# Two-layer block with differential attention, SSD, local attention and gated merging

A Trainium2 kernel in Tile, and a series of changes to it. Each change is traced through the code, then its result is given.

`build` runs `DEPTH` = 2 layers over 640 tokens, held feature-major as tiles of `NT` columns and mostly worked in two halves of 320. Each projection in `feat` takes weights and activations already split into F32R high and low parts and accumulates three products per feature block in one of the three `mm` banks, which an `evac` function then empties. Each `diff_attn` query tile builds two score maps in a three-bank `s` tile, turns them into one weight map in `soft` on the Vector and Scalar engines, and transposes the result for the value product. Gate logits and partial merges pass through the DRAM tiles `thd` and `accd`. Tile's semaphores and pool slots order the engines and the DMAs.

## The inputs

The reference program's inputs, by name, type and shape:

~~~text
x_prompt: float32 [1, 128, 1024]
x_sample: float32 [1, 512, 1024]
cache_diff_k: float32 [1, 2, 256, 4, 128]
cache_diff_v: float32 [1, 2, 256, 4, 128]
cache_na_k: float32 [1, 2, 256, 8, 64]
cache_na_v: float32 [1, 2, 256, 8, 64]
state_ssd: float32 [1, 2, 2, 8, 64, 64]
c: float32 [1, 1024]
c_ctx: float32 [1024]
norm_g: float32 [2, 1024]
w_ada: float32 [2, 1024, 3072]
b_ada: float32 [2, 3072]
w_in: float32 [2, 1024, 8464]
lam_q1: float32 [2, 64]
lam_k1: float32 [2, 64]
lam_q2: float32 [2, 64]
lam_k2: float32 [2, 64]
diff_subln_g: float32 [2, 128]
conv_w: float32 [2, 5, 768]
conv_b: float32 [2, 768]
dt_bias: float32 [2, 2, 8]
a_log: float32 [2, 2, 8]
d_skip: float32 [2, 2, 8]
ssd_norm_g: float32 [2, 512]
na_rpb: float32 [2, 8, 15, 31]
w_br_a: float32 [2, 512, 1024]
w_br_b: float32 [2, 512, 1024]
w_br_c: float32 [2, 512, 1024]
w_out: float32 [2, 1024, 1024]
final_g: float32 [1024]
~~~

## The kernel

This version passes the check below. Parts that the changes do not touch are left out, as marked.

~~~python
from contextlib import ExitStack
from itertools import chain
import math
import numpy as np
import concourse.bass as bass
import concourse.tile as tile
from concourse import mybir
F32 = mybir.dt.float32
F32R = mybir.dt.float32r
AF = mybir.ActivationFunctionType
ALU = mybir.AluOpType
AX = mybir.AxisListType
PSUM = bass.MemoryType.PSUM
DRAM = bass.MemoryType.DRAM
DEPTH = 2
NT = 640
EPS = 1e-6
NEG = -1e30
SWAP = [(i + 16) % 32 for i in range(32)]
CA_Q, CA_K, CA_V, CA_G = 0, 512, 1024, 1536
CB_Z, CB_X, CB_DT = 2048, 2560, 3328
CC_Q, CC_K, CC_V, CC_G = 3344, 3856, 4368, 4880
C_M = 5392
FEAT = [c + 128 * i for c, n in ((CB_X, 6), (CA_K, 4), (CA_Q, 4), (CA_G, 4), (CC_V, 4), (CC_K, 4), (CC_Q, 4), (CC_G, 4), (C_M, 24))
        for i in range(n)]
FEAT_AT = {c: i for i, c in enumerate(FEAT)}
L1 = (0,)
LA = ((), (1, 2), (3, 4), (5, 6, 7))
LC = ((0,), (1,), (2,), (3, 4, 5, 6, 7))
MA = ((), (0,), (1,), (2, 3))
M_ID, M_TF, M_TB, M_LE, M_GE, M_ONE = range(6)
def host_layout(inp):
    f = np.float32
    a = {}
    A = np.ascontiguousarray
    x = np.concatenate([inp["x_prompt"][0], inp["x_sample"][0]], axis=0)
    a["x"] = A(x.T.reshape(8, 128, NT))
    w = np.asarray(inp["w_in"]).reshape(DEPTH, 8, 128, -1)
    a["w_feat"] = A(np.stack([w[:, :, :, c:c + 128] for c in FEAT], axis=1).transpose(0, 1, 3, 2, 4))
# ... lines 40 to 94 left out
OUTS = {
# ... lines 96 to 102 left out
class Net:
    def __init__(self, nc, tc, a, o, dump=None):
        self.nc, self.tc, self.a, self.o = nc, tc, a, o
        self.dump = dump or (lambda *_: None)
    def pool(self, name, bufs=1, side="right", space=None):
        kw = dict(name=name, bufs=bufs, reuse_waits="tile")
        if space is None:
            kw["side"] = side
        else:
            kw["space"] = space
        return self.tc.tile_pool(**kw)
    def dma(self, out, in_):
        self.nc.sync.dma_start(out=out, in_=in_)
    def weights(self, src, k, n):
        nc = self.nc
        view = lambda t: t[:, 0:k * n].rearrange("p (k n) -> p k n", k=k)
        raw = view(self.wraw.tile([128, 1056], F32, tag="raw", name="raw"))
        self.dma(raw, src)
        hi = view(self.whi.tile([128, 1056], F32R, tag="hi", name="hi"))
        lo = view(self.wlo.tile([128, 1056], F32R, tag="lo", name="lo"))
# ... lines 123 to 126 left out
    def w_part(self, l, m, part):
        return self.weights(self.a["w_feat"][l, m, :, 4 * part:4 * part + 4], 4, 128)
    def w_in(self, l, c):
        return self.weights(self.a["w_feat"][l, FEAT_AT[c]], 8, 128)
    def bank(self):
        return self.mm.tile([128, 512], F32, tag="mm", name="mm")
    def feat(self, w, rhs, evac, m=0, halves=(0, 1), part=None):
        nc = self.nc
        if part is not None:
            rhs = rhs[4 * part:4 * part + 4]
        K = len(rhs)
        for half in halves:
            ps = self.bank()[:, 0:320]
            for k in range(K):
                wh, wl = (t[:, k, m * 128:(m + 1) * 128] for t in w)
                rh, rl = (t[:, half * 320:(half + 1) * 320] for t in rhs[k])
                for n, (s, r) in enumerate(((wh, rh), (wh, rl), (wl, rh))):
                    nc.tensor.matmul(ps, lhsT=s, rhs=r, start=(k == 0 and n == 0), stop=(k == K - 1 and n == 2))
            evac(half, ps)
    def tok(self, w, t, n):
        nc = self.nc
        ps = self.bank()[:, 0:n]
        for k in range(8):
            hi, lo = w[k // 4]
            th, tl = (x[:, t * 128:(t + 1) * 128] for x in self.h[k])
            wh, wl = hi[:, k % 4, 0:n], lo[:, k % 4, 0:n]
            for q, (s, r) in enumerate(((th, wh), (th, wl), (tl, wh))):
                nc.tensor.matmul(ps, lhsT=s, rhs=r, start=(k == 0 and q == 0), stop=(k == 7 and q == 2))
        return ps
    def rstd(self, pool, ps, scale, n, eps_scale=1.0):
        nc = self.nc
        v = pool.tile([128, n], F32, tag=f"rv{n}", name="rv")
        nc.vector.tensor_scalar(out=v, in0=ps, scalar1=scale, scalar2=EPS, op0=ALU.mult, op1=ALU.add)
        r = pool.tile([128, n], F32, tag=f"rs{n}", name="rs")
        nc.gpsimd.tensor_tensor(out=r, in0=v, in1=self.mhalf[:, 0:n], op=ALU.pow)
        return r
    def diag(self, d, r):
        for t in range(5):
            self.nc.vector.tensor_scalar(out=d[:, t * 128:(t + 1) * 128], in0=self.ident, scalar1=r[:, t:t + 1],
                                         scalar2=None, op0=ALU.mult)
    def colsum(self, ps, sq, n0):
        for t in range(5):
            self.nc.tensor.matmul(ps[:, n0 + t:n0 + t + 1], lhsT=sq[:, t * 128:(t + 1) * 128], rhs=self.ones[:, 0:1],
                                  start=True, stop=True)
    def load(self, names):
        for k in names:
            self.sm[k] = self.const.tile(list(self.a[k].shape), F32, name=k)
            self.dma(self.sm[k], self.a[k])
    def load_first(self):
        nc, a, c = self.nc, self.a, self.const
# ... lines 177 to 179 left out
        cc = self.sm["cc"]
        self.ident = self.masks[:, M_ID, :]
        self.ones = self.masks[:, M_ONE, :]
        self.mhalf = c.tile([128, 8], F32, name="mhalf")
        nc.vector.memset(self.mhalf, -0.5)
        self.sc = c.tile([128, 8, 32], F32, name="sc")
        nc.vector.memset(self.sc, 0.0)
        th = c.tile([128, 8, 2], F32, name="cth")
        nc.scalar.activation(th, cc, AF.Tanh, scale=0.5)
        nc.vector.tensor_scalar(out=th, in0=th, scalar1=0.5, scalar2=0.5, op0=ALU.mult, op1=ALU.add)
        nc.vector.tensor_tensor(out=self.sc[:, :, 0:2], in0=th, in1=cc, op=ALU.mult)
    def load_rest(self):
        nc, c = self.nc, self.const
        self.load(["conv_w", "conv_b", "dt_bias", "a_log", "d_skip", "lam", "subln", "ssd_g", "final_g", "rope"])
        self.rope = self.sm["rope"]
        self.trir = c.tile([128, 2, 128], F32R, name="trir")
        nc.vector.tensor_copy(self.trir, self.masks[:, M_TF:M_TB + 1, :])
    def ada_part(self, src, bias, dst, raws, p, pp):
        nc = self.nc
        ps = pp.tile([128, 512], F32, tag="ada", name="ada")[:, 0:256]
        for k in range(8):
            raw = raws()
            self.dma(raw.rearrange("p (s n) -> p s n", s=src(k).shape[1]), src(k))
            for g in range(4):
                nc.tensor.matmul(ps[32 * g:32 * g + 32, :], lhsT=self.sc[:, k, :], rhs=raw[:, 256 * g:256 * g + 256],
                                 start=(k == 0), stop=(k == 7))
            yield
        sb = p.tile([128, 256], F32, tag="asb", name="asb", bufs=1)
        nc.scalar.activation(sb, ps, AF.Copy)
        pt = pp.tile([128, 512], F32, tag="ada", name="adat").rearrange("p (b n) -> p b n", b=4)
        for b in range(2):
            nc.tensor.transpose(pt[:, b, :], sb[:, b * 128:(b + 1) * 128], self.ident)
        nc.vector.tensor_tensor(out=dst.rearrange("p (g b) e -> p b g e", b=2),
                                in0=pt[:, 0:2, :].rearrange("p b (g c) -> p b g c", g=4)[:, :, :, 0:2],
                                in1=bias.rearrange("p (g b) -> p b g", b=2).unsqueeze(3).to_broadcast([128, 2, 4, 2]), op=ALU.add)
    def ada(self, l, out, raws, p, pp):
        nc = self.nc
        for c in range(2):
            t = self.const.tile([128, 2, 4, 2], F32, name=f"ss{l}{c}")
            bias = p.tile([128, 8], F32, tag="ab", name="ab", bufs=1)
            nc.vector.tensor_copy(bias.rearrange("p (s b) -> p s b", s=2),
                                  self.sm["b_ada"][:, l, 0:16].rearrange("p (s c b) -> p s c b", s=2, c=2)[:, :, c])
            yield from self.ada_part(
                lambda k: self.a["w_ada"][l, 0:2, k, :, 512 * c:512 * c + 512].rearrange("s p n -> p s n"), bias,
                t.rearrange("p s b e -> p (s b) e"), raws, p, pp)
            ng = self.sm["norm_g"][:, l, 4 * c:4 * c + 4].unsqueeze(2).to_broadcast([128, 4, 2])
            nc.vector.scalar_tensor_tensor(out=t[:, 1], in0=t[:, 1], scalar=1.0, in1=ng, op0=ALU.add, op1=ALU.mult)
            out.append(t)
    def ada_gate(self, l, out, raws, p, pp):
        g = self.const.tile([128, 8, 2], F32, name=f"gate{l}")
        yield from self.ada_part(lambda k: self.a["w_ada"][l, 2, k].rearrange("p (s n) -> p s n", s=2),
                                 self.sm["b_ada"][:, l, 16:24], g, raws, p, pp)
        self.nc.vector.tensor_scalar(out=g, in0=g, scalar1=0.5, scalar2=None, op0=ALU.mult)
        out.append(g)
    def rms_x(self, x, half, pool, pp):
# ... lines 235 to 237 left out
        acc = pool.tile([128, 320], F32, tag="acc", name="acc", bufs=2)
        nc.scalar.activation(acc, x[0][:, h], AF.Square)
        for k in range(1, 8):
            sq = pool.tile([128, 320], F32, tag="sq", name="sq", bufs=2)
# ... lines 242 to 244 left out
        ps = pp.tile([128, 512], F32, tag="ms", name="ms", bufs=1)
        v = pool.tile([128, 3], F32, tag="v", name="v", bufs=2)
        r = pool.tile([128, 3], F32, tag="r", name="r", bufs=2)
# ... lines 248 to 251 left out
        rb = pp.tile([128, 512], F32, tag="rb", name="rb", bufs=2)[:, 0:320]
        d = pool.tile([128, 320], F32, tag="d", name="d", bufs=2)
# ... lines 254 to 259 left out
    def norm(self, l, x, half, ss, p, pp):
        self.norm_part(l, x, half, ss, self.rms_x(x, half, p, pp), range(8), p)
    def norm_part(self, l, x, half, ss, rb, ks, p):
        nc = self.nc
        h = slice(half * 320, half * 320 + 320)
        for k in ks:
            t = p.tile([128, 320], F32, tag="t", name="t", bufs=4)
# ... lines 267 to 273 left out
    def gate_in(self, l, c, p):
        nc = self.nc
        th = p.tile([128, NT], F32, tag="gate", name="gate")
        def evac(half, ps):
            t = th[:, half * 320:half * 320 + 320]
            nc.scalar.activation(t, ps, AF.Tanh, scale=0.5)
            nc.vector.scalar_tensor_tensor(out=t, in0=t, scalar=1.0, in1=ps, op0=ALU.add, op1=ALU.mult)
        self.feat(self.w_in(l, c), self.h, evac)
        return th
    def put_y(self, m, y):
        nc = self.nc
        hi, lo = self.y[m]
        nc.scalar.activation(hi, y, AF.Copy)
        nc.vector.tensor_tensor(out=lo, in0=y, in1=hi, op=ALU.subtract)
    def diff_v(self, l, hp, p):
        nc, a, o = self.nc, self.a, self.o
        vh = p.tile([128, 6, 256], F32R, tag="vh", name="vh")
        vl = p.tile([128, 6, 256], F32R, tag="vl", name="vl")
        vx = p.tile([128, 256], F32, tag="vx", name="vx")
        vr = p.tile([128, 2, 256], F32, tag="vr", name="vr")
        self.dma(vr, a["cvd"][l, :, :, hp * 256:(hp + 1) * 256])
        nc.scalar.activation(vh[:, 4:6, :], vr, AF.Copy)
        nc.vector.tensor_tensor(out=vl[:, 4:6, :], in0=vr, in1=vh[:, 4:6, :], op=ALU.subtract)
        w = [self.weights(a["w_v"][l, hp, i], 4, 256) for i in range(2)]
        for t in range(5):
            ps = self.tok(w, t, 256)
            if t == 0:
                nc.scalar.activation(vx, ps, AF.Copy)
                self.dma(o["nvd"][l, :, hp * 256:(hp + 1) * 256], vx)
            else:
                nc.scalar.activation(vh[:, t - 1, :], ps, AF.Copy)
                nc.vector.tensor_tensor(out=vl[:, t - 1, :], in0=ps, in1=vh[:, t - 1, :], op=ALU.subtract)
        return vh, vl, vx
    def diff_prep(self, l, p, cp):
        nc = self.nc
        lam_init = 0.8 - 0.6 * math.exp(-0.3 * l)
        lm = p.tile([128, 8], F32, name="lm")
        lt = p.tile([128, 2, 64], F32, name="lt")
# ... lines 312 to 317 left out
        sg = cp.tile([128, 1], F32, tag="sg", name="sg")
# ... lines 319 to 321 left out
    def lat_part(self, half):
        return (slice(128, 320), slice(0, 192)) if half == 0 else (slice(0, 320), slice(192, 512))
    def rope_in(self, l, c, out, ctx, p):
        nc = self.nc
        def evac(half, ps):
            s, d = self.lat_part(half)
            n = d.stop - d.start
            if half == 0:
                nc.scalar.activation(ctx, ps[:, 0:128], AF.Copy)
            sh = p.tile([128, 320], F32, tag="sh", name="sh", bufs=2)[:, 0:n]
            nc.vector.tensor_tensor(out=out[:, d], in0=ps[:, s], in1=self.rope[:, 0, d], op=ALU.mult)
            nc.vector.stream_shuffle(sh, ps[:, s], mask=SWAP)
            nc.gpsimd.tensor_tensor(out=sh, in0=sh, in1=self.rope[:, 1, d], op=ALU.mult)
            nc.vector.tensor_tensor(out=out[:, d], in0=out[:, d], in1=sh, op=ALU.add)
        self.feat(self.w_in(l, c), self.h, evac)
    def diff_kq(self, l, h, p):
        nc, a, o = self.nc, self.a, self.o
        half = (slice(0, 64), slice(64, 128))
        ks = [p.tile([128, 768], F32R, tag=f"ks{m}", name="ks", bufs=2) for m in range(2)]
        qh = [p.tile([128, 512], F32R, tag=f"qh{m}", name="qh", bufs=2) for m in range(2)]
        ql = [p.tile([128, 512], F32R, tag=f"ql{m}", name="ql", bufs=2) for m in range(2)]
        kx = p.tile([128, 128], F32, tag="kx", name="kx", bufs=2)
        qx = p.tile([128, 128], F32, tag="qx", name="qx", bufs=2)
        kr = p.tile([128, 768], F32, tag="kr", name="kr")
        self.dma(kr[:, 512:768], a["ckd"][l, h])
        self.rope_in(l, CA_K + 128 * h, kr[:, 0:512], kx, p)
        self.dma(o["nkd"][l, h], kx)
        for m in range(2):
            own, other = half[m], half[1 - m]
            nc.scalar.activation(ks[m][own, :], kr[own, :], AF.Copy)
            nc.vector.tensor_tensor(out=ks[m][other, :], in0=kr[own, :], in1=ks[m][own, :], op=ALU.subtract)
        qr = p.tile([128, 512], F32, tag="qr", name="qr")
        self.rope_in(l, CA_Q + 128 * h, qr, qx, p)
        for m in range(2):
            qd = p.tile([128, 512], F32, tag="qd", name="qd", bufs=2)
            self.dma(qd[half[0], :], qr[half[m], :])
            self.dma(qd[half[1], :], qr[half[m], :])
            nc.scalar.activation(qh[m], qd, AF.Copy)
            nc.vector.tensor_tensor(out=ql[m], in0=qd, in1=qh[m], op=ALU.subtract)
        return ks, qh, ql, kx, qx
    def diff_attn(self, l, h, v, kq, nlam, p, cp, ps, pp, after_ctx):
        nc = self.nc
        half = (slice(0, 64), slice(64, 128))
        j = h % 2
        vh, vl, vx = v
        ks, qh, ql, kx, qx = kq
        of = cp.tile([128, NT], F32, tag="of", name="of", bufs=4)
        zz = cp.tile([128, 5, 2], F32, tag="zz", name="zz", bufs=2)
        def soft(s, n, t):
            st = p.tile([128, 4], F32, tag="st", name="st", bufs=3)
            e = [p.tile([128, 768], F32, tag=f"e{m}", name="e", bufs=1)[:, 0:n] for m in range(2)]
            nc.vector.tensor_reduce(out=st[:, 0:2], in_=s, axis=AX.X, op=ALU.max)
            nc.vector.tensor_scalar(out=st[:, 0:2], in0=st[:, 0:2], scalar1=-0.125, scalar2=None, op0=ALU.mult)
            for m in range(2):
                nc.scalar.activation(e[m], s[:, m], AF.Exp, bias=st[:, m:m + 1], scale=0.125, accum_out=zz[:, t, m:m + 1])
            nc.vector.reciprocal(st[:, 2:3], zz[:, t, 1:2])
            nc.vector.tensor_scalar(out=st[:, 3:4], in0=st[:, 2:3], scalar1=zz[:, t, 0:1], scalar2=nlam, op0=ALU.mult,
                                    op1=ALU.mult)
            nc.vector.scalar_tensor_tensor(out=e[0], in0=e[1], scalar=st[:, 3:4], in1=e[0], op0=ALU.mult, op1=ALU.add)
            return e[0]
        def bank3():
            return ps.tile([128, 1536], F32, tag="s", name="s")
# ... lines 384 to 387 left out
        pt = pp.tile([128, 4, 128], F32, tag="t", name="t")
        nc.tensor.transpose(pt[:, 0, :], e, self.ident)
        px = p.tile([128, 128], F32, tag="px", name="px")
        nc.scalar.activation(px, pt[:, 0, :], AF.Copy)
        ov = pp.tile([128, 512], F32, tag="o", name="o")
        nc.tensor.matmul(ov[:, 0:128], lhsT=vx[:, j * 128:(j + 1) * 128], rhs=px, start=True, stop=True)
        nc.scalar.activation(of[:, 0:128], ov[:, 0:128], AF.Copy)
        after_ctx()
        for qp in range(2):
            ph = p.tile([128, 6, 256], F32R, tag="ph", name="ph")
            pl = p.tile([128, 6, 256], F32R, tag="pl", name="pl")
            for qi in range(2):
                qt = 2 * qp + qi
                s = bank3()
                qs = slice(qt * 128, (qt + 1) * 128)
                for m in range(2):
                    c0 = (512, 0)[m]
                    for i, q in enumerate((qh[m], ql[m])):
                        nc.tensor.matmul(s[:, m * 768 + c0:m * 768 + c0 + 256], lhsT=q[:, qs], rhs=ks[m][:, c0:c0 + 256],
                                         start=(i == 0), stop=(i == 1))
                for m in range(2):
                    c0 = (0, 256)[m]
                    nc.tensor.matmul(s[:, m * 768 + c0:m * 768 + c0 + 512], lhsT=qh[m][:, qs], rhs=ks[m][:, c0:c0 + 512],
                                     start=True, stop=False)
                for m in range(2):
                    c0 = (0, 256)[m]
                    nc.tensor.matmul(s[:, m * 768 + c0:m * 768 + c0 + 512], lhsT=ql[m][half[m], qs],
                                     rhs=ks[m][half[m], c0:c0 + 512], start=False, stop=True)
                e = soft(s.rearrange("p (m n) -> p m n", m=2), 768, 1 + qt)
                for b in range(2):
                    pt = pp.tile([128, 4, 128], F32, tag="t", name="t")
                    for i in range(3):
                        kt = 3 * b + i
                        nc.tensor.transpose(pt[:, i, :], e[:, kt * 128:(kt + 1) * 128], self.ident)
                    dst = (slice(None), slice(3 * b, 3 * b + 3), slice(qi * 128, qi * 128 + 128))
                    nc.scalar.activation(ph[dst], pt[:, 0:3, :], AF.Copy)
                    nc.vector.tensor_tensor(out=pl[dst], in0=pt[:, 0:3, :], in1=ph[dst], op=ALU.subtract)
            ov = pp.tile([128, 512], F32, tag="o", name="o")
            for kt in range(6):
                sv = slice(j * 128, (j + 1) * 128)
                for n, (x, q) in enumerate(((vh, ph), (vh, pl), (vl, ph))):
                    nc.tensor.matmul(ov[:, 0:256], lhsT=x[:, kt, sv], rhs=q[:, kt, :], start=(kt == 0 and n == 0),
                                     stop=(kt == 5 and n == 2))
            nc.scalar.activation(of[:, 128 + qp * 256:384 + qp * 256], ov[:, 0:256], AF.Copy)
        return of, zz
    def diff_norm(self, att, cp, pp):
        nc = self.nc
        of, zz = att
        sq = cp.tile([128, NT], F32, tag="diag", name="sq")
        nc.scalar.activation(sq, of, AF.Square)
        ov = pp.tile([128, 512], F32, tag="o", name="o")
        self.colsum(ov, sq, 0)
        rz = cp.tile([128, 5], F32, tag="rz", name="rz")
        nc.vector.reciprocal(rz, zz[:, :, 0])
        ms = cp.tile([128, 5], F32, tag="ms", name="ms")
        nc.vector.tensor_tensor(out=ms, in0=ov[:, 0:5], in1=rz, op=ALU.mult)
        nc.vector.tensor_tensor(out=ms, in0=ms, in1=rz, op=ALU.mult)
        r = self.rstd(cp, ms, 1.0 / 128, 5)
        nc.vector.tensor_tensor(out=r, in0=r, in1=rz, op=ALU.mult)
        d = cp.tile([128, NT], F32, tag="diag", name="diag")
        self.diag(d, r)
        return d
    def diff_out(self, l, h, att, d, g, sg, pp):
        nc = self.nc
        of, zz = att
        for half in range(2):
            ps = pp.tile([128, 512], F32, tag="o", name="o")[:, 0:320]
            nc.tensor.matmul(ps, lhsT=self.ones, rhs=d[:, half * 320:(half + 1) * 320], start=True, stop=True)
            t = of[:, half * 320:half * 320 + 320]
            nc.vector.scalar_tensor_tensor(out=t, in0=t, scalar=sg, in1=ps, op0=ALU.mult, op1=ALU.mult)
        nc.gpsimd.tensor_tensor(out=of, in0=of, in1=g, op=ALU.mult)
        self.dump(f"ya{l}_{h}", of)
        self.put_y(h, of)
    def ssd(self, l):
        nc, a, o, sm = self.nc, self.a, self.o, self.sm
        with ExitStack() as es:
            p = es.enter_context(self.pool("ssd"))
            pa = es.enter_context(self.pool("ps_a", space=PSUM))
            def bank(tag, bufs=1):
                return pa.tile([128, 512], F32, tag=tag, name=tag, bufs=bufs)
            cw = p.tile([128, 6, 5], F32, name="cw")
            cb = p.tile([128, 6], F32, name="cb")
            nc.vector.tensor_scalar(out=cw, in0=sm["conv_w"][:, l], scalar1=0.5, scalar2=None, op0=ALU.mult)
            nc.vector.tensor_scalar(out=cb, in0=sm["conv_b"][:, l], scalar1=0.5, scalar2=None, op0=ALU.mult)
            gz = p.tile([128, 4], F32, name="gz")
            nc.vector.tensor_scalar(out=gz, in0=sm["ssd_g"][:, l], scalar1=0.5, scalar2=None, op0=ALU.mult)
            ds = p.tile([128, 8], F32, name="ds")
            nc.vector.tensor_tensor(out=ds, in0=sm["d_skip"][:, l, 0:8], in1=sm["d_skip"][:, l, 8:16], op=ALU.add)
            xt = p.tile([128, 5, 512], F32, name="xt")
            bt = p.tile([128, 5, 128], F32, name="bt")
            bf = p.tile([128, NT], F32, name="bf")
            cf = p.tile([128, NT], F32, name="cf")
            sz = p.tile([128, 5, 512], F32, name="sz")
            dt = p.tile([128, 5, 16], F32, name="dt")
            with self.pool("conv") as q:
                pads = [None] * 4
                def xbc(m, half, w):
                    if half == 0:
                        pad = pads[m % 4] = self.stage.tile([128, 648], F32, tag=("th", "ac")[m % 2], name="pad")
# ... lines 487 to 489 left out
                    def evac_sum(half, ps):
                        t = self.pre[m]
                        for s, d in ((((0, 128), (2, 130)), ((128, 320), (134, 326))) if half == 0 else (((0, 320), (326, 646)),)):
                            nc.vector.tensor_tensor(out=pad[:, d[0]:d[1]], in0=ps[:, s[0]:s[1]],
                                                    in1=t[:, 320 * half + s[0]:320 * half + s[1]], op=ALU.add)
                    def evac(half, ps):
                        if half == 0:
                            nc.scalar.activation(pad[:, 2:130], ps[:, 0:128], AF.Copy)
                            nc.scalar.activation(pad[:, 134:326], ps[:, 128:320], AF.Copy)
                        else:
                            nc.scalar.activation(pad[:, 326:646], ps, AF.Copy)
# ... lines 501 to 508 left out
                for m in range(6):
# ... lines 510 to 516 left out
                    if m < 4:
                        v = q.tile([128, NT], F32, tag="v", name="v", bufs=2)
# ... lines 519 to 527 left out
                    th = q.tile([128, NT], F32, tag="cth", name="cth", bufs=2)
# ... lines 529 to 551 left out
            ab = p.tile([128, 5, 16], F32, name="ab")
            nc.vector.scalar_tensor_tensor(out=ab, in0=dt, scalar=-1.0, in1=dt, op0=ALU.mult, op1=ALU.max)
            nc.scalar.activation(ab, ab, AF.Exp, scale=-1.0)
            sr = p.tile([128, 5, 16], F32, name="sr")
# ... lines 556 to 558 left out
            s2 = p.tile([128, 5, 16], F32, name="s2")
# ... lines 560 to 567 left out
            aa = p.tile([128, 16], F32, name="aa")
            nc.scalar.activation(aa, sm["a_log"][:, l], AF.Exp)
            la = p.tile([128, 5, 16], F32, name="la")
            nc.vector.scalar_tensor_tensor(out=la, in0=dt, scalar=-1.0, in1=aa.unsqueeze(1).to_broadcast([128, 5, 16]),
                                           op0=ALU.mult, op1=ALU.mult)
            lh = p.tile([128, 5, 16], F32R, name="lh")
            ll = p.tile([128, 5, 16], F32R, name="ll")
# ... lines 575 to 581 left out
            ex = p.tile([128, 6, 5, 8], F32, name="ex")
            nc.scalar.activation(ex.rearrange("p a b c -> p (a b c)"), dps[:, 0:240], AF.Exp)
            wd = p.tile([128, 2, 5, 8], F32, name="wd")
            for d in range(2):
                nc.vector.tensor_tensor(out=wd[:, d], in0=ex[:, d], in1=dt[:, :, d * 8:d * 8 + 8], op=ALU.mult)
            dd = p.tile([128, 2, 5, 4], F32, name="dd")
            nc.vector.tensor_copy(dd[0:64], ex[0:64, 4:6, :, 0:4])
            nc.vector.tensor_copy(dd[64:128], ex[64:128, 4:6, :, 4:8])
            hs = p.tile([128, 4, 2, 256], F32, name="hs")
            self.dma(hs[:, 0, 0, :], a["st"][l, :, 0, :])
            self.dma(hs[:, 3, 1, :], a["st"][l, :, 1, :])
            def states(c, d):
                xw = p.tile([128, 8, 64], F32, tag="xw", name="xw", bufs=2)
# ... lines 595 to 601 left out
            for d in range(2):
                s = states(0, d)
                so = p.tile([128, 256], F32, tag="so", name="so")
# ... lines 605 to 617 left out
            for c in range(5):
                tk = slice(c * 128, (c + 1) * 128)
                cps = pa.tile([128, 2, 512], F32, tag="w", name="w")
# ... lines 621 to 623 left out
                cbf = p.tile([128, 2, 128], F32, tag="cbf", name="cbf")
                cbb = p.tile([128, 2, 128], F32, tag="cbb", name="cbb")
# ... lines 626 to 630 left out
                for g in range(2):
                    sg = bank("g")
                    for d in range(2):
                        for i, src in enumerate((lh, ll)):
                            rh = p.tile([128, 4, 128], F32R, tag=f"rh{i}", name="rh", bufs=2)
# ... lines 636 to 644 left out
                    ee = p.tile([128, 4, 128], F32, tag="ee", name="ee", bufs=2)
                    nc.scalar.activation(ee.rearrange("p h n -> p (h n)"), sg, AF.Exp)
                    ma = p.tile([128, 4, 128], F32, tag="ma", name="ma", bufs=2)
# ... lines 648 to 657 left out
                ysb = p.tile([128, 512], F32, tag="ysb", name="ysb")
# ... lines 659 to 662 left out
                if c > 0:
                    yo = pa.tile([128, 2, 512], F32, tag="w", name="w")
# ... lines 665 to 667 left out
                    for d in range(2):
                        ty = p.tile([128, 2, 4, 64], F32, tag="ty", name="ty")
# ... lines 670 to 675 left out
                st = p.tile([128, 1], F32, tag="yst", name="yst", bufs=2)
                sq = p.tile([128, 512], F32, tag="ty", name="ysq")
# ... lines 678 to 683 left out
                yf = p.tile([128, 4, 128], F32, tag="yf", name="yf")
# ... lines 685 to 691 left out
    def na_vkq(self, l, hp, p, pp, after_v=lambda: None):
        nc, a, o = self.nc, self.a, self.o
        half = (slice(0, 64), slice(64, 128))
        bias = p.tile([128, 2, 3, 256], F32, tag="bias", name="bias", bufs=2)
        for r in range(8):
            self.dma(bias[16 * r:16 * r + 16].rearrange("p j v (k n) -> p (j v k) n", k=4),
                     a["rpb"][l, :, 2 * hp:2 * hp + 2, :, :, 7 - r:15 - r, :].rearrange("c j v k i n -> c (j v k) (i n)"))
        def rows(x):
            return slice(0, 3) if x == 0 else slice(3, 8)
        def by_block(dst, ps, x, scale=1.0):
            s, _ = self.lat_part(x)
            src = ps[:, s].rearrange("p (r b c) -> p b r c", b=8, c=8)
            d = dst.rearrange("p (b r c) -> p b r c", r=8, c=8)
            nc.scalar.activation(d[:, 1:8, rows(x)], src[:, 0:7], AF.Copy, scale=scale)
            nc.scalar.activation(d[:, 0, rows(x)], src[:, 7], AF.Copy, scale=scale)
        vx = p.tile([128, 128], F32, tag="vx", name="vx")
        vf = p.tile([128, 512], F32, tag="vf", name="vf")
        def evac_v(x, ps):
            if x == 0:
                nc.scalar.activation(vx, ps[:, 0:128], AF.Copy)
            by_block(vf, ps, x)
# ... lines 713 to 715 left out
        vs = p.tile([128, 6, 2, 2, 64], F32R, tag="vs", name="vs", bufs=2)
        vr = p.tile([128, 2, 2, 64], F32, tag="vr", name="vr")
# ... lines 718 to 720 left out
        pt = pp.tile([128, 4, 2, 64], F32, tag="t", name="t")
# ... lines 722 to 725 left out
        pt = pp.tile([128, 4, 128], F32, tag="t", name="t")
        nc.tensor.transpose(pt[:, 0, :], vx, self.ident)
        vt = p.tile([128, 128], F32, tag="vt", name="vt")
        nc.scalar.activation(vt, pt[:, 0, :], AF.Copy)
        kx = p.tile([128, 128], F32, tag="kx", name="kx")
        kf = p.tile([128, 768], F32, tag="kf", name="kf")
        self.dma(kf[:, 512:768], a["ckn"][l, hp])
        def evac_k(x, ps):
            if x == 0:
                nc.scalar.activation(kx, ps[:, 0:128], AF.Copy)
            by_block(kf[:, 0:512], ps, x)
        self.feat(self.w_in(l, CC_K + 128 * hp), self.h, evac_k)
        self.dma(o["nkn"][l, hp], kx)
        ks = [p.tile([128, 768], F32R, tag=f"ks{j}", name="ks") for j in range(2)]
# ... lines 740 to 743 left out
        qx = p.tile([128, 128], F32, tag="qx", name="qx")
        qf = p.tile([128, 512], F32, tag="qf", name="qf")
        def evac_q(x, ps):
            if x == 0:
                nc.scalar.activation(qx, ps[:, 0:128], AF.Copy, scale=0.125)
            s, _ = self.lat_part(x)
            nc.scalar.activation(qf.rearrange("p (i r c) -> p i r c", i=4, r=8)[:, :, rows(x)],
                                 ps[:, s].rearrange("p (r i c) -> p i r c", i=4, c=16), AF.Copy, scale=0.125)
        self.feat(self.w_in(l, CC_Q + 128 * hp), self.h, evac_q)
        qh, ql = [], []
        for j in range(2):
            qd = p.tile([128, 512], F32, tag="qd", name="qd")
            self.dma(qd[half[0], :], qf[half[j], :])
            self.dma(qd[half[1], :], qf[half[j], :])
            qh.append(p.tile([128, 512], F32R, tag=f"qh{j}", name="qh"))
            ql.append(p.tile([128, 512], F32R, tag=f"ql{j}", name="ql"))
# ... lines 760 to 762 left out
    def na_ctx(self, vkq, y, p, ps, pp):
# ... lines 764 to 766 left out
        st = p.tile([128, 8], F32, tag="st", name="st", bufs=3)
        e = p.tile([128, 512], F32, tag="e", name="e", bufs=2)[:, 0:256].rearrange("p (j n) -> p j n", j=2)
        for j in range(2):
            s = ps.tile([128, 512], F32, tag="s", name="s", bufs=2)[:, 0:128]
# ... lines 771 to 776 left out
        pt = pp.tile([128, 4, 128], F32, tag="t", name="t")
        for j in range(2):
            nc.tensor.transpose(pt[:, j, :], e[:, j], self.ident)
        px = p.tile([128, 2, 128], F32, tag="px", name="px")
        nc.scalar.activation(px, pt[:, 0:2, :], AF.Copy)
        ov = pp.tile([128, 512], F32, tag="o", name="o")
# ... lines 783 to 785 left out
    def na_head(self, j, vkq, y, p, ps, pp):
# ... lines 787 to 789 left out
        ph = p.tile([128, 4, 4, 128], F32R, tag="ph", name="ph")
        pl = p.tile([128, 4, 4, 128], F32R, tag="pl", name="pl")
        for i in range(4):
            s = ps.tile([128, 512], F32, tag="s", name="s", bufs=2)
# ... lines 794 to 798 left out
            st = p.tile([128, 8], F32, tag="st", name="st", bufs=3)
            e = p.tile([128, 512], F32, tag="e", name="e", bufs=2)
# ... lines 801 to 810 left out
            pt = pp.tile([128, 4, 128], F32, tag="t", name="t")
# ... lines 812 to 815 left out
        ov = pp.tile([128, 512], F32, tag="o", name="o")
        def pv(t, out, sel, first=False, last=False):
            lw = vs[:, t, j].rearrange("p x e -> p (x e)")
            for x, q in enumerate((ph, pl)):
                nc.tensor.matmul(out, lhsT=lw, rhs=sel(q), start=(first and x == 0), stop=(last and x == 1))
# ... lines 821 to 825 left out
        pv(0, ov[:, 0:128], lambda q: q[:, 0, 0, :])
        pv(0, ov[:, 384:512], lambda q: q[:, 3, 1, :], last=True)
        t2 = p.tile([64, 512], F32, tag="t2", name="t2")
        nc.scalar.activation(t2, ov[64:128, :], AF.Copy)
        tiles = lambda v: v.rearrange("p (i r c) -> p i r c", i=4, r=8)
        nc.vector.tensor_tensor(out=y[half[j], 128:640].rearrange("p (r i c) -> p i r c", r=8, i=4), in0=tiles(ov[0:64, :]),
                                in1=tiles(t2), op=ALU.add)
    def na_out(self, l, hp, y, g):
        self.nc.vector.scalar_tensor_tensor(out=y, in0=y, scalar=0.5, in1=g, op0=ALU.mult, op1=ALU.mult)
        self.dump(f"yc{l}_{hp}", y)
    def logit(self, l, b, m):
        nc = self.nc
        th = self.stage.tile([128, NT], F32, tag="th", name="th")
        def evac(half, ps):
            nc.scalar.activation(th[:, half * 320:half * 320 + 320], ps, AF.Tanh, scale=0.5)
        self.feat(self.w_in(l, C_M + 1024 * b + 128 * m), self.h, evac)
        return th
    def merge(self, l, b, m, wb, accd, first=False, mg=None, thd=None):
        nc = self.nc
        if thd is None:
            th = self.logit(l, b, m)
        else:
            th = self.stage.tile([128, NT], F32, tag="th", name="th")
            self.dma(th, thd[m])
        if not first:
            ac = self.stage.tile([128, NT], F32, tag="ac", name="ac")
            self.dma(ac, accd[m])
        def evac(half, ps):
            s = slice(half * 320, half * 320 + 320)
            nc.vector.scalar_tensor_tensor(out=th[:, s], in0=th[:, s], scalar=1.0, in1=ps, op0=ALU.add, op1=ALU.mult)
        self.feat(wb, self.y, evac, m % 2)
        if not first:
            nc.vector.tensor_tensor(out=th, in0=th, in1=ac, op=ALU.add)
        if mg is None:
            self.dma(accd[m], th)
        else:
            self.dump(f"mg{l}_{m}", th)
            hi, lo = mg[m]
            nc.scalar.activation(hi, th, AF.Copy)
            nc.vector.tensor_tensor(out=lo, in0=th, in1=hi, op=ALU.subtract)
    def logits(self, l, b, ms):
        for m in ms:
            self.dma(self.thd[b, m], self.logit(l, b, m))
    def merges(self, l, b, mps, accd, spilled=(), **kw):
        for mp in mps:
            wb = self.weights(self.a["w_br"][l, b, mp], 4, 256)
            for j in range(2):
                m = 2 * mp + j
                self.merge(l, b, m, wb, accd, thd=self.thd[b] if m in spilled else None, **kw)
    def out_proj(self, l, mg, x, gate, half):
        nc, a = self.nc, self.a
        for m in range(8):
            def evac(_, ps):
                for e, s, d in (((0, slice(0, 128), slice(0, 128)), (1, slice(128, 320), slice(128, 320))) if half == 0
                                else ((1, slice(0, 320), slice(320, 640)),)):
                    nc.vector.scalar_tensor_tensor(out=x[m][:, d], in0=ps[:, s], scalar=gate[:, m, e:e + 1], in1=x[m][:, d],
                                                   op0=ALU.mult, op1=ALU.add)
            self.feat(self.weights(a["w_out"][l, m], 8, 128), mg, evac, halves=(half,))
    def build(self):
        nc, tc, a, o = self.nc, self.tc, self.a, self.o
        with ExitStack() as es:
            E = es.enter_context
# ... lines 888 to 892 left out
            ypool = E(self.pool("y", side="left"))
            self.stage = E(self.pool("stage", bufs=2, side="left"))
            self.mm = E(self.pool("mm", bufs=3, space=PSUM))
            dram = E(tc.tile_pool(name="dram", bufs=1, space=DRAM))
            self.h = [tuple(hpool.tile([128, NT], F32R, name=f"h{s}{k}") for s in "hl") for k in range(8)]
            self.y = [tuple(ypool.tile([128, NT], F32R, name=f"y{s}{k}") for s in "hl") for k in range(4)]
            xd = dram.tile([8, 128, NT], F32, name="xd")
            accd = dram.tile([8, 128, NT], F32, name="accd")
            self.thd = dram.tile([3, 8, 128, NT], F32, name="thd")
            src = a["x"]
            self.side = iter(())
            self.load_first()
            self.pre = None
            self.pre_end = ExitStack()
            pre = self.pre_end.enter_context(self.pool("pre", side="left"))
            with self.pool("x0") as xp, self.pool("aw0", bufs=9) as wp, self.pool("ps_a0", space=PSUM) as pp:
                x = [xp.tile([128, NT], F32, name=f"x{k}") for k in range(8)]
                for k in range(8):
                    self.dma(x[k], src[k])
                nxt = []
                ada = self.ada(0, nxt, lambda: wp.tile([128, 1024], F32, tag="aw", name="aw"), wp, pp)
                for _ in range(8):
                    next(ada)
                w = [self.w_part(0, m, 0) for m in range(2)]
                for _ in ada:
                    pass
                with self.pool("norm") as np_:
                    rb = [self.rms_x(x, half, np_, pp) for half in range(2)]
                    for half in range(2):
                        self.norm_part(0, x, half, nxt, rb[half], range(4), np_)
                    self.pre = []
                    for m in range(6):
                        t = pre.tile([128, NT], F32, name=f"pre{m}")
                        self.pre.append(t)
                        self.feat(w[m] if m < 2 else self.w_part(0, m, 0), self.h,
                                  lambda half, ps: nc.scalar.activation(t[:, half * 320:half * 320 + 320], ps, AF.Copy), part=0)
                        if m == 1:
                            for half in range(2):
                                self.norm_part(0, x, half, nxt, rb[half], range(4, 8), np_)
                self.load_rest()
            for l in range(DEPTH):
                with ExitStack() as ph:
                    with self.pool("dv") as vp:
# ... lines 936 to 941 left out
                        with self.pool("diff") as p, self.pool("ps_d", space=PSUM) as ps:
                            nlam, sg = self.diff_prep(l, p, cp)
                            kq = self.diff_kq(l, 0, p)
                            pend = []
                            for h in range(4):
                                att = self.diff_attn(l, h, v, kq, nlam, p, cp, ps, pp, lambda: pend and pend.pop()())
                                if h < 3:
                                    kq = self.diff_kq(l, h + 1, p)
                                if h == 0:
                                    self.merges(l, 1, range(4), accd, first=True, spilled=range(8))
                                g = self.gate_in(l, CA_G + 128 * h, cp)
                                self.logits(l, 0, LA[h])
                                if h == 1:
                                    v = self.diff_v(l, 1, vp)
                                d = self.diff_norm(att, cp, pp)
                                pend.append(lambda h=h, att=att, d=d, g=g: self.diff_out(l, h, att, d, g, sg, pp))
                    with self.pool("na") as p, self.pool("ps_n", space=PSUM) as ps:
                        ys, gate, nxt = [], [], []
                        raws = lambda: self.wraw.tile([128, 1056], F32, tag="raw", name="raw")[:, 0:1024]
                        self.side = chain(self.ada_gate(l, gate, raws, cp, ps),
                                          self.ada(l + 1, nxt, raws, cp, ps) if l + 1 < DEPTH else ())
                        vkq = self.na_vkq(l, 0, p, pp, lambda: pend and pend.pop()())
                        for hp in range(4):
                            y = cp.tile([128, NT], F32, tag="of", name="y", bufs=4)
                            ys.append(y)
                            self.na_ctx(vkq, y, p, ps, pp)
                            for j in range(2):
                                self.na_head(j, vkq, y, p, ps, pp)
                            if hp < 3:
                                vkq = self.na_vkq(l, hp + 1, p, pp)
                            self.merges(l, 0, MA[hp], accd, spilled=range(8))
                            g = self.gate_in(l, CC_G + 128 * hp, cp)
                            self.logits(l, 2, LC[hp])
                            self.na_out(l, hp, y, g)
                        for hp in range(4):
                            self.put_y(hp, ys[hp])
                        for _ in self.side:
                            pass
                with self.pool("tail") as tp, self.pool("ps_x", space=PSUM) as pp:
                    mg = [tuple(tp.tile([128, NT], F32R, name=f"mg{s}{k}") for s in "hl") for k in range(8)]
                    self.merges(l, 2, range(4), accd, mg=mg, spilled=range(8))
                    with self.pool("x") as xp, self.pool("norm") as np_:
                        x = [xp.tile([128, NT], F32, name=f"x{k}") for k in range(8)]
                        for k in range(8):
                            self.dma(x[k], src[k])
                        for half in range(2):
                            h = slice(half * 320, half * 320 + 320)
                            self.out_proj(l, mg, x, gate[0], half)
                            if l + 1 < DEPTH:
                                for k in range(8):
                                    self.dma(xd[k][:, h], x[k][:, h])
                                self.norm(l + 1, x, half, nxt, np_, pp)
                            else:
                                rb = self.rms_x(x, half, np_, pp)
                                for k in range(8):
# ... lines 997 to 1001 left out
def host_outputs(r):
    y = r["y"].reshape(1024, NT).T
    A = np.ascontiguousarray
    nkd = r["nkd"].transpose(0, 3, 1, 2)[None]
    nvd = r["nvd"].reshape(DEPTH, 128, 4, 128)[None]
    nkn = r["nkn"].transpose(0, 3, 1, 2).reshape(1, DEPTH, 128, 8, 64)
    nvn = r["nvn"].transpose(0, 3, 1, 2).reshape(1, DEPTH, 128, 8, 64)
    nst = r["nst"].reshape(DEPTH, 2, 64, 2, 4, 64).transpose(0, 3, 1, 4, 5, 2).reshape(1, DEPTH, 2, 8, 64, 64)
    return tuple(A(v) for v in (y[None, 0:128], y[None, 128:640], nkd, nvd, nkn, nvn, nst))
def kernel(**inputs):
# ... lines 1012 to 1015 left out
    a = {k: nc.dram_tensor("in_" + k, v.shape, mybir.dt.from_np(v.dtype), kind="ExternalInput").ap() for k, v in arrays.items()}
    o = {k: nc.dram_tensor("out_" + k, s, F32, kind="ExternalOutput").ap() for k, s in OUTS.items()}
# ... lines 1018 to 1022 left out
~~~

## The check

Each version is built for the chip and then run in the instruction-level simulator with its race detector on. The run must end, and the outputs must be finite and agree with the reference within bounds. A version can fail by a data race (a PSUM bank conflict among them), a semaphore race, a deadlock, NaN or inf, wrong values, a read of memory that it has not written, or a refusal by the build. The simulator fills memory that was never written with NaN and refuses most reads of bytes that still belong to an earlier tile. Tile gives a tile its slot at its first write; tiles of one tag take their slots in the order in which the code first writes them, while other ready work may be reordered; a deadlock over slots is found when the kernel is built.

## Change 1, to the kernel above

~~~diff
--- before.py
+++ after.py
@@ -26,7 +26,8 @@
 FEAT_AT = {c: i for i, c in enumerate(FEAT)}
 L1 = (0,)
 LA = ((), (1, 2), (3, 4), (5, 6, 7))
-LC = ((0,), (1,), (2,), (3, 4, 5, 6, 7))
+L2 = (0,)
+LC = ((1,), (2,), (3,), (4, 5, 6, 7))
 MA = ((), (0,), (1,), (2, 3))
 M_ID, M_TF, M_TB, M_LE, M_GE, M_ONE = range(6)
 def host_layout(inp):
@@ -193,6 +194,10 @@
         self.load(["conv_w", "conv_b", "dt_bias", "a_log", "d_skip", "lam", "subln", "ssd_g", "final_g", "rope"])
         self.rope = self.sm["rope"]
         self.trir = c.tile([128, 2, 128], F32R, name="trir")
+        self.onesr = c.tile([10, 128], F32R, name="onesr")
+        nc.vector.tensor_copy(self.onesr, self.ones[0:10, :])
+        self.five = c.tile([10, 5], F32, name="five")
+        nc.vector.tensor_tensor(out=self.five, in0=self.ident[0:10, 0:5], in1=self.ident[0:10, 5:10], op=ALU.add)
         nc.vector.tensor_copy(self.trir, self.masks[:, M_TF:M_TB + 1, :])
     def ada_part(self, src, bias, dst, raws, p, pp):
         nc = self.nc
@@ -444,15 +449,21 @@
         nc.vector.tensor_tensor(out=ms, in0=ms, in1=rz, op=ALU.mult)
         r = self.rstd(cp, ms, 1.0 / 128, 5)
         nc.vector.tensor_tensor(out=r, in0=r, in1=rz, op=ALU.mult)
-        d = cp.tile([128, NT], F32, tag="diag", name="diag")
-        self.diag(d, r)
+        rr = cp.tile([128, 2, 5], F32R, tag="rr", name="rr")
+        nc.vector.tensor_copy(rr[:, 0], r)
+        nc.vector.tensor_tensor(out=rr[:, 1], in0=r, in1=rr[:, 0], op=ALU.subtract)
+        pt = ov[0:10, 128:256]
+        nc.tensor.transpose(pt, rr.rearrange("p a b -> p (a b)").bitcast(F32), self.ident)
+        d = cp.tile([128, NT], F32R, tag="diag", name="rows")[0:10]
+        nc.vector.tensor_tensor(out=d.rearrange("p (t n) -> p t n", t=5), in0=pt.unsqueeze(1).to_broadcast([10, 5, 128]),
+                                in1=self.five.unsqueeze(2).to_broadcast([10, 5, 128]), op=ALU.mult)
         return d
     def diff_out(self, l, h, att, d, g, sg, pp):
         nc = self.nc
         of, zz = att
         for half in range(2):
             ps = pp.tile([128, 512], F32, tag="o", name="o")[:, 0:320]
-            nc.tensor.matmul(ps, lhsT=self.ones, rhs=d[:, half * 320:(half + 1) * 320], start=True, stop=True)
+            nc.tensor.matmul(ps, lhsT=self.onesr, rhs=d[:, half * 320:(half + 1) * 320], start=True, stop=True)
             t = of[:, half * 320:half * 320 + 320]
             nc.vector.scalar_tensor_tensor(out=t, in0=t, scalar=sg, in1=ps, op0=ALU.mult, op1=ALU.mult)
         nc.gpsimd.tensor_tensor(out=of, in0=of, in1=g, op=ALU.mult)
@@ -840,15 +851,16 @@
             nc.scalar.activation(th[:, half * 320:half * 320 + 320], ps, AF.Tanh, scale=0.5)
         self.feat(self.w_in(l, C_M + 1024 * b + 128 * m), self.h, evac)
         return th
-    def merge(self, l, b, m, wb, accd, first=False, mg=None, thd=None):
-        nc = self.nc
+    def merge(self, l, b, m, wb, accd, first=False, mg=None, thd=None, more=None):
+        nc = self.nc
+        stage = more if more is not None and m > 1 else self.stage
         if thd is None:
             th = self.logit(l, b, m)
         else:
-            th = self.stage.tile([128, NT], F32, tag="th", name="th")
+            th = stage.tile([128, NT], F32, tag="th", name="th")
             self.dma(th, thd[m])
         if not first:
-            ac = self.stage.tile([128, NT], F32, tag="ac", name="ac")
+            ac = stage.tile([128, NT], F32, tag="ac", name="ac")
             self.dma(ac, accd[m])
         def evac(half, ps):
             s = slice(half * 320, half * 320 + 320)
@@ -955,12 +967,13 @@
                                     v = self.diff_v(l, 1, vp)
                                 d = self.diff_norm(att, cp, pp)
                                 pend.append(lambda h=h, att=att, d=d, g=g: self.diff_out(l, h, att, d, g, sg, pp))
+                    self.logits(l, 2, L2)
                     with self.pool("na") as p, self.pool("ps_n", space=PSUM) as ps:
+                        vkq = self.na_vkq(l, 0, p, pp, lambda: pend and pend.pop()())
                         ys, gate, nxt = [], [], []
                         raws = lambda: self.wraw.tile([128, 1056], F32, tag="raw", name="raw")[:, 0:1024]
-                        self.side = chain(self.ada_gate(l, gate, raws, cp, ps),
-                                          self.ada(l + 1, nxt, raws, cp, ps) if l + 1 < DEPTH else ())
-                        vkq = self.na_vkq(l, 0, p, pp, lambda: pend and pend.pop()())
+                        self.side = chain(self.ada_gate(l, gate, raws, p, ps),
+                                          self.ada(l + 1, nxt, raws, p, ps) if l + 1 < DEPTH else ())
                         for hp in range(4):
                             y = cp.tile([128, NT], F32, tag="of", name="y", bufs=4)
                             ys.append(y)
@@ -977,9 +990,9 @@
                             self.put_y(hp, ys[hp])
                         for _ in self.side:
                             pass
-                with self.pool("tail") as tp, self.pool("ps_x", space=PSUM) as pp:
+                with self.pool("tail") as tp, self.pool("more", bufs=3) as more, self.pool("ps_x", space=PSUM) as pp:
                     mg = [tuple(tp.tile([128, NT], F32R, name=f"mg{s}{k}") for s in "hl") for k in range(8)]
-                    self.merges(l, 2, range(4), accd, mg=mg, spilled=range(8))
+                    self.merges(l, 2, range(4), accd, mg=mg, spilled=range(8), more=more)
                     with self.pool("x") as xp, self.pool("norm") as np_:
                         x = [xp.tile([128, NT], F32, name=f"x{k}") for k in range(8)]
                         for k in range(8):
~~~

The change replaces the `diag` product in `diff_norm` with a ten-row transposed operand for `onesr`, moves four of branch 2's `logits` a step earlier and the start of `self.side` later, and adds the pool `more`. Two things are to be checked: whether `onesr` times `d` gives every partition each token's `r`, and whether the tiles moved into `p` and `more` fit and get their slots without a cycle of waits.

`rr[:, 0]` is `r` rounded to F32R and `rr[:, 1]` its remainder, so row `5a + b` of `pt` is `rr[:, a, b]`. `self.five[i, t]` is 1 for `i = t` and `i = t + 5`, else 0, so block `t` of `d` keeps two of ten rows. The ones in `onesr` add them, and every partition gets token `n`'s `r[n, t]` in column `128t + n`. `pt` shares a bank with `ov[:, 0:5]`, which `ms` read before `r` existed.

`asb` and `ab`, 1,056 bytes, move from `cp` to `p`; both pools are open in the `na` block, and `for _ in self.side` drains the generators inside it. `more` takes 2 x 3 x 2,560 = 15,360 bytes. With `mg` 40,960, `x` 20,480 and the printed norm tiles about 12,850, the tail needs about 89,650, under the 92,752 of the printed `diff`, `dv`, `of`, `gate` and `diag` tiles that already fit. For its slot, `th` for `m` = 5 waits for `lo` of `m` = 2, whose loads precede it, so these waits run backward. `L2` and `LC` cover `m` = 0 to 7 once.

Verdict: it passes the check.

Result: the version passed the check.

## Change 2, on top of change 1

This one passes the check and is taken as given; a later change starts from it.

~~~diff
--- before.py
+++ after.py
@@ -161,10 +161,6 @@
         r = pool.tile([128, n], F32, tag=f"rs{n}", name="rs")
         nc.gpsimd.tensor_tensor(out=r, in0=v, in1=self.mhalf[:, 0:n], op=ALU.pow)
         return r
-    def diag(self, d, r):
-        for t in range(5):
-            self.nc.vector.tensor_scalar(out=d[:, t * 128:(t + 1) * 128], in0=self.ident, scalar1=r[:, t:t + 1],
-                                         scalar2=None, op0=ALU.mult)
     def colsum(self, ps, sq, n0):
         for t in range(5):
             self.nc.tensor.matmul(ps[:, n0 + t:n0 + t + 1], lhsT=sq[:, t * 128:(t + 1) * 128], rhs=self.ones[:, 0:1],
~~~

## Change 3, to the kernel above

~~~diff
--- before.py
+++ after.py
@@ -339,7 +339,7 @@
         half = (slice(0, 64), slice(64, 128))
         ks = [p.tile([128, 768], F32R, tag=f"ks{m}", name="ks", bufs=2) for m in range(2)]
         qh = [p.tile([128, 512], F32R, tag=f"qh{m}", name="qh", bufs=2) for m in range(2)]
-        ql = [p.tile([128, 512], F32R, tag=f"ql{m}", name="ql", bufs=2) for m in range(2)]
+        ql = p.tile([128, 512], F32R, tag="ql", name="ql", bufs=2)
         kx = p.tile([128, 128], F32, tag="kx", name="kx", bufs=2)
         qx = p.tile([128, 128], F32, tag="qx", name="qx", bufs=2)
         kr = p.tile([128, 768], F32, tag="kr", name="kr")
@@ -357,7 +357,7 @@
             self.dma(qd[half[0], :], qr[half[m], :])
             self.dma(qd[half[1], :], qr[half[m], :])
             nc.scalar.activation(qh[m], qd, AF.Copy)
-            nc.vector.tensor_tensor(out=ql[m], in0=qd, in1=qh[m], op=ALU.subtract)
+            nc.vector.tensor_tensor(out=ql[half[m], :], in0=qd[half[m], :], in1=qh[m][half[m], :], op=ALU.subtract)
         return ks, qh, ql, kx, qx
     def diff_attn(self, l, h, v, kq, nlam, p, cp, ps, pp, after_ctx):
         nc = self.nc
@@ -401,18 +401,14 @@
                 s = bank3()
                 qs = slice(qt * 128, (qt + 1) * 128)
                 for m in range(2):
-                    c0 = (512, 0)[m]
-                    for i, q in enumerate((qh[m], ql[m])):
-                        nc.tensor.matmul(s[:, m * 768 + c0:m * 768 + c0 + 256], lhsT=q[:, qs], rhs=ks[m][:, c0:c0 + 256],
-                                         start=(i == 0), stop=(i == 1))
-                for m in range(2):
-                    c0 = (0, 256)[m]
-                    nc.tensor.matmul(s[:, m * 768 + c0:m * 768 + c0 + 512], lhsT=qh[m][:, qs], rhs=ks[m][:, c0:c0 + 512],
-                                     start=True, stop=False)
-                for m in range(2):
-                    c0 = (0, 256)[m]
-                    nc.tensor.matmul(s[:, m * 768 + c0:m * 768 + c0 + 512], lhsT=ql[m][half[m], qs],
-                                     rhs=ks[m][half[m], c0:c0 + 512], start=False, stop=True)
+                    for c0, n in (((0, 512), (512, 256)), ((0, 256), (256, 512)))[m]:
+                        nc.tensor.matmul(s[:, m * 768 + c0:m * 768 + c0 + n], lhsT=qh[m][:, qs], rhs=ks[m][:, c0:c0 + n],
+                                         start=(m, c0) != (1, 0), stop=False)
+                for chunks in ((2, 1), (0, 0), (1, 2)):
+                    for m, c in enumerate(chunks):
+                        last = (m, c) in ((0, 1), (1, 0), (1, 2))
+                        nc.tensor.matmul(s[:, m * 768 + 256 * c:m * 768 + 256 * c + 256], lhsT=ql[half[m], qs],
+                                         rhs=ks[m][half[m], 256 * c:256 * c + 256], start=False, stop=last)
                 e = soft(s.rearrange("p (m n) -> p m n", m=2), 768, 1 + qt)
                 for b in range(2):
                     pt = pp.tile([128, 4, 128], F32, tag="t", name="t")
~~~

The change packs both maps' query remainders into one `ql` tile and reorders the score matmuls into `s`, with new start flags and 256-column remainder chunks. Two things are to be checked: whether the written-bits at `s[:, 768:1024]` are clear when the matmul with `start=False` first writes there, and whether the `ql` matmuls add the matching remainder exactly once to every score column.

A bank holds 512 fp32 columns. The `qh` matmul on `s[:, 512:768]` has its start flag set, so it clears the bits of `s[:, 512:1024]` and sets only its own; map 1's `start=False` matmul then finds columns 768 to 1023 clear and overwrites. `ql[half[m], :]` is map `m`'s remainder, and `chunks` visits 2, 0, 1 for map 0 and 1, 0, 2 for map 1, so each column gets it once.

What decides is the bank each chunk hits. In issue order: map 0 writes 512:768 in the middle bank, map 1 writes 1024:1280 in the last, map 0 writes 0:256 in the first, and map 1 writes 768:1024, the middle bank again. Map 0's operands start at partition 0 and map 1's at 64, with 64 rows each: two row tiles. The Trainium skill's page "PSUM — Partial Sum Buffer" says that different row tiles cannot access one bank at the same time and that software must synchronise them. No other engine reads `s` before `soft`, so no wait separates these matmuls. The two middle-bank writes race on all 128 partitions.

Verdict: it fails with a data race.

Result: the version failed with a data race.

~~~text
PsumBankConflict: PSUM bank conflict (core 0): PE WRITE(s_2933) and the earlier PE WRITE(s_2933) both use PSUM bank 6, partitions 0-31, and nothing orders them: the earlier instruction is PE instruction #1486 and engine PE is only synchronized with PE instructions through #1469. PSUM collision: two Tensor Engine matmuls from different row tiles (stationary operands at SBUF partitions 0 and 64, tiling mode 64x128) write the same PSUM bank quadrant (partitions 0-127 and 0-127) without ordering. The PE array runs different row tiles of one tiling mode concurrently; on trn2 this is NRT error 1004 (PSUM_COLLISION) at 4 or more fp32 columns per matmul and silently wrong sums at 1-2 columns. Order the two with a semaphore wait, or put them on different banks. (neuron-cc's scheduler fences such pairs, in a pass concourse does not run; Tile serializes the accesses to each PSUM bank.)
[cut]
~~~

## Change 4, on top of change 2

~~~diff
--- before.py
+++ after.py
@@ -853,10 +853,10 @@
         if thd is None:
             th = self.logit(l, b, m)
         else:
-            th = stage.tile([128, NT], F32, tag="th", name="th")
+            th = self.stage.tile([128, NT], F32, tag="th", name="th")
             self.dma(th, thd[m])
         if not first:
-            ac = stage.tile([128, NT], F32, tag="ac", name="ac")
+            ac = self.stage.tile([128, NT], F32, tag="ac", name="ac")
             self.dma(ac, accd[m])
         def evac(half, ps):
             s = slice(half * 320, half * 320 + 320)
@@ -915,13 +915,16 @@
             pre = self.pre_end.enter_context(self.pool("pre", side="left"))
             with self.pool("x0") as xp, self.pool("aw0", bufs=9) as wp, self.pool("ps_a0", space=PSUM) as pp:
                 x = [xp.tile([128, NT], F32, name=f"x{k}") for k in range(8)]
-                for k in range(8):
-                    self.dma(x[k], src[k])
+                def load_x(half):
+                    for k in range(8):
+                        self.dma(x[k][:, half * 320:half * 320 + 320], src[k][:, half * 320:half * 320 + 320])
+                load_x(0)
                 nxt = []
                 ada = self.ada(0, nxt, lambda: wp.tile([128, 1024], F32, tag="aw", name="aw"), wp, pp)
                 for _ in range(8):
                     next(ada)
                 w = [self.w_part(0, m, 0) for m in range(2)]
+                load_x(1)
                 for _ in ada:
                     pass
                 with self.pool("norm") as np_:
~~~

The change makes `merge` take `th` and `ac` from `self.stage` again, and splits the first load of `x` into two `load_x` calls, the second after the `w_part` loads. Two things are to be checked: whether both halves of every `x[k]` are written before `rms_x` and `norm_part` read them, and whether the kernel builds with `more` open but holding no tile.

`load_x(0)` writes columns 0 to 319 of all eight `x[k]`, and `load_x(1)` writes 320 to 639, which together make `NT` = 640. Both calls stand before `rb = [self.rms_x(x, half, np_, pp) for half in range(2)]` and before either `norm_part`, so Tile makes each read wait for the DMA that wrote its columns. Ahead of `load_x(1)` come eight steps of `ada`, which take eight of the nine `aw` slots, and two `w_part` loads; none of them reads `x`, so no load waits for a reader of the second half.

A pool's bytes are the slots of its tags. `merge` still computes `stage` but takes both tiles from `self.stage`, so `more` has no tag, no slot and no bytes to place. `self.stage` has `bufs=2`: in the tail, `th` and `ac` for `m` from 2 on reuse the slots of `m - 2`. Those are free once merge `m - 2` has added `ac` and written `hi` and `lo`, which needs nothing that the code issues later. The waits all point backward, so the build finds no circle.

Verdict: it passes the check.

Result: the version passed the check.
